# A change to a kernel

A Trainium2 kernel in Tile. Each change is traced through the code before it is run; then its result is given, and at the end why.

## The inputs

From the reference program:

~~~python
D_MODEL = 1024
BATCH = 1
SEQ = 1024
DEPTH = 1
DEC_BATCH = 8
DEC_SEQ = 4
PAST_LEN = 8192
PAGE_SIZE = 128
HEAD_DIM = 64
N_HEADS = D_MODEL // 128
N_KV_HEADS = 2
Q_GROUP = N_HEADS // N_KV_HEADS
WINDOW = 128
ATTN_WIDTH = N_HEADS * HEAD_DIM
KV_WIDTH = N_KV_HEADS * HEAD_DIM
SSM_WIDTH = D_MODEL // 2
GROUP_CH = 16
SSM_GROUPS = SSM_WIDTH // GROUP_CH
SSM_STATE = 64
D_FF = 4 * D_MODEL
IN_COLS = ATTN_WIDTH + 2 * KV_WIDTH + SSM_WIDTH + 2 * D_MODEL
EPS = 1e-6
DT_MIN = 0.001
DT_MAX = 0.1
NEG_INF = -1e30
kernel_name = "gated_s5_swa_sink_hybrid_step"
_drawn_inputs = setup_inputs
def setup_inputs(seed: int = 0) -> dict:
    key = jax.random.key(seed)
    ks = jax.random.split(key, 32)
    f32 = jnp.float32
    nrm = lambda k, shape, s: jax.random.normal(k, shape, f32) * s
    rows = min(WINDOW, PAST_LEN)
    L, G, P, GC = DEPTH, SSM_GROUPS, SSM_STATE, GROUP_CH
    n_idx = jnp.arange(P, dtype=f32)
    return {
        'x_prompt': nrm(ks[0], (BATCH, SEQ, D_MODEL), 1.0),
        'x_sample': nrm(ks[1], (DEC_BATCH, DEC_SEQ, D_MODEL), 1.0),
        'cache_k': nrm(ks[2], (L, DEC_BATCH, rows, N_KV_HEADS, HEAD_DIM), 1.0),
        'cache_v': nrm(ks[3], (L, DEC_BATCH, rows, N_KV_HEADS, HEAD_DIM), 1.0),
        'state_ssm_re': nrm(ks[4], (L, DEC_BATCH, G, P), 0.5),
        'state_ssm_im': nrm(ks[5], (L, DEC_BATCH, G, P), 0.5),
        'norm1_g': 1.0 + nrm(ks[6], (L, D_MODEL), 0.02),
        'w_in': nrm(ks[7], (L, D_MODEL, IN_COLS), D_MODEL ** -0.5),
        'b_gate': nrm(ks[8], (L, 2 * D_MODEL), 0.01),
        'q_norm_g': 1.0 + nrm(ks[9], (L, HEAD_DIM), 0.02),
        'k_norm_g': 1.0 + nrm(ks[10], (L, HEAD_DIM), 0.02),
        'attn_sinks': nrm(ks[11], (L, N_HEADS), 0.5),
        'lam_re': -0.5 + nrm(ks[12], (L, G, P), 0.01),
        'lam_im': math.pi * n_idx + nrm(ks[13], (L, G, P), 0.01),
        'log_step': jax.random.uniform(ks[14], (L, G), f32, math.log(DT_MIN), math.log(DT_MAX)),
        'b_re': nrm(ks[15], (L, G, P, GC), (2 * GC) ** -0.5),
        'b_im': nrm(ks[16], (L, G, P, GC), (2 * GC) ** -0.5),
        'c_re': nrm(ks[17], (L, G, GC, P), P ** -0.5),
        'c_im': nrm(ks[18], (L, G, GC, P), P ** -0.5),
        'd_skip': nrm(ks[19], (L, SSM_WIDTH), 1.0),
        'w_glu': nrm(ks[20], (L, SSM_WIDTH, SSM_WIDTH), SSM_WIDTH ** -0.5),
        'b_glu': nrm(ks[21], (L, SSM_WIDTH), 0.01),
        'w_attn_o': nrm(ks[22], (L, ATTN_WIDTH, D_MODEL), ATTN_WIDTH ** -0.5),
        'w_ssm_o': nrm(ks[23], (L, SSM_WIDTH, D_MODEL), SSM_WIDTH ** -0.5),
        'w_out': nrm(ks[24], (L, D_MODEL, D_MODEL), D_MODEL ** -0.5),
        'norm2_g': 1.0 + nrm(ks[25], (L, D_MODEL), 0.02),
        'w_up': nrm(ks[26], (L, D_MODEL, D_FF), D_MODEL ** -0.5),
        'w_down': nrm(ks[27], (L, D_FF, D_MODEL), D_FF ** -0.5),
    }
def setup_inputs(seed=0):
    import zlib
    import numpy as np
    out = dict(_drawn_inputs(seed))
    spreads = {}
    factors = {'b_gate': 27.57,
     'q_norm_g': 8.0,
     'attn_sinks': 26.107,
     'lam_re': 16.419,
     'b_glu': 58.028,
     'norm2_g': 3.163}
    for name, (base, spread) in spreads.items():
        noise = np.random.default_rng([zlib.crc32(name.encode()), seed]).standard_normal(out[name].shape)
        drawn = base * np.exp(spread * noise) if base else spread * noise
        out[name] = __import__('jax').numpy.asarray(drawn.astype(out[name].dtype))
    for name, factor in factors.items():
        out[name] = (out[name] * factor).astype(out[name].dtype)
    return out
~~~

## The kernel

This version passes the check below. Parts that the changes do not touch are left out, as marked.

~~~python
import math
from contextlib import ExitStack
import numpy as np
import concourse.bacc as bacc
import concourse.bass as bass
import concourse.tile as tile
from concourse import bass_utils, mybir
from concourse._compat import with_exitstack
F32 = mybir.dt.float32
F32R = mybir.dt.float32r
I32 = mybir.dt.int32
AF = mybir.ActivationFunctionType
# ... lines 13 to 15 left out
D = 1024
SEQ = 1024
NB = 8
NS = 4
T = SEQ + NB * NS
CH = T // 3
# ... lines 22 to 24 left out
NH = 8
NG = 32
P = 128
# ... lines 28 to 30 left out
TH = T // 2
# ... lines 32 to 50 left out
def trunk_kernel(ctx, tc, xt, wts, wff, pp_d, cp_d, g1_d, abias, sbias, ckt, cvr, ck_tail, cv_tail,
                 yt, kp, vp, hpr, kc_o, vc_o, kn_o, vn_o, hsr, hsi):
    nc = tc.nc
    mm_ = nc.tensor.matmul
    V = nc.vector
    A = nc.scalar
    G = nc.gpsimd
    chunks = [slice(c * CH, (c + 1) * CH) for c in range(3)]
    cpool = ctx.enter_context(tc.tile_pool(name="cpool", bufs=1))
    apool = ctx.enter_context(tc.tile_pool(name="apool", bufs=1))
    tpool = ctx.enter_context(tc.tile_pool(name="tpool", bufs=3))
    wpool = ctx.enter_context(tc.tile_pool(name="wpool", bufs=2))
    dpool = ctx.enter_context(tc.tile_pool(name="dpool", bufs=1, space=DRAM))
    def newT(name):
        return tpool.tile([P, T], F32, tag="T", name=name)
    def newT2(name, dt=F32):
        return tpool.tile([P, T], dt, tag="T2", name=name)
    g1 = cpool.tile([P, 8], F32, name="g1")
    nc.sync.dma_start(g1, g1_d)
    last = [None]
    def pin(d, after=True):
        if after and last[0]:
            tc.add_manual_dep(
                d.ins, last[0],
                mybir.DependencyInfo(mybir.DependencyClass.NoSync, mybir.DependencyReason.DATA),
                reason="load order",
            )
        last[0] = d.ins.name
    def follow(x, *names):
        for n in names:
            tc.add_manual_dep(
                x.ins, n,
                mybir.DependencyInfo(mybir.DependencyClass.NoSync, mybir.DependencyReason.DATA),
                reason="issue order",
            )
        return x.ins.name
    def in_turn(xs, *names):
        for x in xs:
            names = (follow(x, *names),)
# ... lines 90 to 94 left out
    def load_part(w, a, b, chain=True):
        (u, raw), whi, wlo = w
        s = slice(a, b)
        pin(nc.sync.dma_start(raw[:, s], wts[u, :, s]), chain)
        A.copy(whi[:, s], raw[:, s])
        V.tensor_sub(wlo[:, s], raw[:, s], whi[:, s].bitcast(F32))
    def load_unit(u, ahead=3000):
        w = open_unit(u)
        with tc.high_priority(offset=ahead):
            load_part(w, 0, 1024, not ahead)
# ... lines 105 to 107 left out
    def mm3(out, b, a, s, first, last):
        (wh, wl), (ah, al) = b, a
        mm_(out, wh, ah[:, s], start=first, stop=False)
        mm_(out, wh, al[:, s], start=False, stop=False)
        mm_(out, wl, ah[:, s], start=False, stop=last)
    def gemm_k(blocks, acts, ps):
        n = len(blocks)
        for i in range(n):
            for c in range(3):
                mm3(ps[c][:, :CH], blocks[i], acts[i], chunks[c], i == 0, i == n - 1)
    def gemm_c(blocks, acts, ps, c):
        n = len(blocks)
        for i in range(n):
            mm3(ps[:, :CH], blocks[i], acts[i], chunks[c], i == 0, i == n - 1)
    def rsqrt(pool, a, shape, tag):
        yi = pool.tile(shape, I32, tag="rs_i", name=f"{tag}_i")
        y = pool.tile(shape, F32, tag="rs_y", name=f"{tag}_y")
        t = pool.tile(shape, F32, tag="rs_t", name=f"{tag}_t")
        V.tensor_scalar(yi, a.bitcast(I32), 1, None, ALU.logical_shift_right)
        V.tensor_scalar(yi, yi, -1.0, 1597463007.0, ALU.mult, ALU.add)
        for it in range(3):
            src = yi.bitcast(F32) if it == 0 else y
            V.tensor_mul(t, src, src)
# ... lines 131 to 141 stand in the diff
        V.tensor_scalar(a[:32, 8:9], ss[:32, 8:9], EPS, None, ALU.add)
        y = rsqrt(pool, a, [P, 9], name)
        yh = pool.tile([P, 9], F32R, tag="rs_yh", name=f"{name}_yh")
        yl = pool.tile([P, 9], F32, tag="rs_yl", name=f"{name}_yl")
        V.tensor_copy(yh, y)
        V.tensor_sub(yl, y, yh.bitcast(F32))
        for d, v in zip(diag, (yh.bitcast(F32), yl)):
            V.tensor_mul(
                d[:, 0:SEQ].rearrange("p (b t) -> p b t", t=P),
                ident.unsqueeze(1).to_broadcast([P, 8, P]), v[:, 0:8].unsqueeze(2).to_broadcast([P, 8, P]),
            )
            V.tensor_scalar(d[:, SEQ:], ident[:, 0:32], v[:, 8:9], None, ALU.mult)
        for c in range(3):
            pb = new_ps(f"{name}_pb")
            for i, d in enumerate(diag):
                mm_(pb[:, :CH], ones1, d[:, chunks[c]], start=(i == 0), stop=(i == 1))
            A.copy(r[:, chunks[c]], pb[:, :CH])
# ... lines 159 to 164 left out
    x2_d = dpool.tile([8, P, T], F32, name="x2_d")
    h_d = dpool.tile([7, P, 16, TH], F32, name="h_d")
    t4_d = dpool.tile([4, P, TH], F32, name="t4_d")
    psx = ctx.enter_context(ExitStack())
    pp1 = psx.enter_context(tc.tile_pool(name="ps", bufs=3, space=PSUM))
    with ExitStack() as ph1:
        def mmt(name):
            return pp1.tile([P, 512], F32, tag="mm", name=name)
        def msa(name):
            return pp1.tile([P, 512], F32, tag="sa", bufs=2, name=name)
        def msb(name):
            return pp1.tile([P, 512], F32, tag="sb", bufs=2, name=name)
        def msc(name):
            return pp1.tile([P, 512], F32, tag="sc", bufs=1, name=name)
        phs = ExitStack()
        sp = phs.enter_context(tc.tile_pool(name="ssm", bufs=1))
# ... lines 181 to 183 left out
        for k in range(8):
            xr = newT(f"xr{k}") if k % 2 == 0 else newT2(f"xr{k}")
            g = g1[:, k : k + 1]
            for s in chunks if k == 0 else (slice(0, T),):
                pin(nc.sync.dma_start(xr[:, s], xt[k, :, s]))
                A.activation(hi8[:, k, s], xr[:, s], AF.Copy, scale=g)
                V.scalar_tensor_tensor(lo8[:, k, s], xr[:, s], g, hi8[:, k, s].bitcast(F32),
                                       ALU.mult, ALU.subtract)
# ... lines 192 to 196 left out
            xrs.append(xr)
        w2 = (
            (U_IN + 2, sp.tile([P, 1152], F32, tag="ut", bufs=2, name="wraw2")[:, :1024]),
            sp.tile([P, 1024], F32R, tag="wint", bufs=2, name="whi2"),
            sp.tile([P, 1024], F32R, tag="wint", bufs=2, name="wlo2"),
        )
        load_part(w2, 0, 1024)
        w01 = [w[1:] for w in w01] + [w2[1:], load_unit(U_IN + 3, ahead=0)]
        def sum_squares(acc, acc2):
            for k, xr in enumerate(xrs):
# ... lines 207 to 210 left out
                else:
                    A.activation(xr if k else acc, xr, AF.Square)
                    if k:
                        V.tensor_add(acc, acc, xr)
            V.tensor_add(acc, acc, acc2)
        cp = cpool.tile([P, CPW], F32, name="cp")
        pin(nc.sync.dma_start(cp, cp_d))
        def C(n, a=0, b=None):
            lo, hi = CP[n]
            return cp[:, lo + a : (hi if b is None else lo + b)]
        ident = C("ident")
        ones1 = cpool.tile([P, P], F32R, name="ones1")
        V.tensor_scalar(ones1, ident, 0.0, 1.0, ALU.mult, ALU.add)
        def evac_r(ps, dst, c):
            with tc.high_priority(offset=3000):
                V.tensor_mul(dst[:, chunks[c]], ps[:, :CH], r1[:, chunks[c]])
        def z_tile(m, dst):
            w = load_unit(U_IN + m)
            for c in range(3):
                ps = mmt(f"z{m}_{c}")
                gemm_c([blk(w, k) for k in range(8)], xacts, ps, c)
                evac_r(ps, dst, c)
        bh = cpool.tile([P, 20], F32, name="bh")
        def gate_tile(m):
            gs = newT2(f"gs{m}")
            z_tile(10 + m, gs)
            A.activation(gs, gs, AF.Tanh, bias=bh[:, m : m + 1], scale=0.5)
            nc.sync.dma_start(g_d[m], gs)
        with phs:
# ... lines 240 to 248 left out
            acc = sp.tile([P, 1152], F32, tag="wt2", name="ssq1")[:, :T]
            acc2 = sp.tile([P, 8, 136], F32, tag="yb", name="ssq1b").rearrange("p a b -> p (a b)")[:, :T]
            diag1 = [newT2(f"diag1{i}", F32R) for i in range(2)]
            sum_squares(acc, acc2)
            def by_time(ap, c=None):
                if c is None:
                    return ap[:, 0:SEQ].rearrange("p (j i) -> p j i", i=8)
                nt = CH if c < 2 else SEQ - 2 * CH
                return ap[:, c * CH : c * CH + nt].rearrange("p (j i) -> p j i", i=8)
            def u_tile(q, ps, scaled):
                un = (newT2 if scaled else newT)(f"un{q}")
                unv = un[:, 0:SEQ].rearrange("p (i j) -> p j i", i=8)
                with tc.high_priority(offset=3000):
                    for c in range(3):
                        nt = CH if c < 2 else SEQ - 2 * CH
                        j0 = c * CH // 8
                        o = unv[:, j0 : j0 + nt // 8, :]
                        pv = ps[c][:, :nt].rearrange("p (j i) -> p j i", i=8)
                        if scaled:
                            V.tensor_mul(o, pv, by_time(r1, c))
                        else:
                            A.copy(o, pv)
                    if scaled:
                        V.tensor_mul(un[:, SEQ:], ps[2][:, SEQ - 2 * CH : CH], r1[:, SEQ:])
                    else:
                        A.copy(un[:, SEQ:], ps[2][:, SEQ - 2 * CH : CH])
                return un
            u0 = [mmt(f"u0_{c}") for c in range(3)]
            u1 = [msa("u1_0"), msa("u1_1"), msc("u1_2")]
            for k in range(8):
                for ps, w in ((u0, w01[0]), (u1, w01[1])):
                    for c in range(3):
# ... lines 281 to 287 stand in the diff
            step = small([P, W])
            A.activation(step, Q("lst"), AF.Exp)
            lrs = small([P, W])
            V.tensor_mul(lrs, Q("lamr"), step)
            mag = small([P, W])
            A.activation(mag, lrs, AF.Exp)
            m8 = small([P, W])
            A.activation(m8, lrs, AF.Exp, scale=8.0)
            th = small([P, 2, W])
            V.tensor_mul(th[:, 0, :], Q("lami"), step)
            MAGIC = 12582912.0
            c1 = 6.28125
            c2 = float(np.float32(np.float64(2 * math.pi - 6.28125) // 2.0**-20 * 2.0**-20))
            c3 = float(np.float32(2 * math.pi - 6.28125 - c2))
            tn = small([P, W])
            def reduce2pi(a, n):
                V.tensor_scalar(n, a, 1.0 / (2 * math.pi), MAGIC, ALU.mult, ALU.add)
                V.tensor_scalar(n, n, -MAGIC, None, ALU.add)
                for cc in (c1, c2, c3):
                    V.scalar_tensor_tensor(a, n, -cc, a, ALU.mult, ALU.add)
            reduce2pi(th[:, 0, :], tn)
            V.tensor_scalar(th[:, 1, :], th[:, 0, :], 8.0, None, ALU.mult)
# ... lines 310 to 312 left out
            V.tensor_scalar(hx, thf, 0.5, None, ALU.mult)
# ... lines 314 to 318 left out
            V.tensor_scalar(sn, z, 1.0 / f(13), None, ALU.mult)
            V.tensor_scalar(cs, z, -1.0 / f(14), None, ALU.mult)
            for kk in (11, 9, 7, 5, 3):
                V.scalar_tensor_tensor(sn, sn, (-1.0) ** ((kk - 1) // 2) / f(kk), z, ALU.add, ALU.mult)
            for kk in (12, 10, 8, 6, 4, 2):
                V.scalar_tensor_tensor(cs, cs, (-1.0) ** (kk // 2) / f(kk), z, ALU.add, ALU.mult)
            V.scalar_tensor_tensor(sn, sn, 1.0, hx, ALU.add, ALU.mult)
            V.tensor_scalar(cs, cs, 1.0, None, ALU.add)
            sin2 = hx.rearrange("p (a g) -> p a g", a=2)
            cos2 = z.rearrange("p (a g) -> p a g", a=2)
            V.scalar_tensor_tensor(hx, sn, 2.0, cs, ALU.mult, ALU.mult)
            V.scalar_tensor_tensor(z, sn, -2.0, sn, ALU.mult, ALU.mult)
            V.tensor_scalar(z, z, 1.0, None, ALU.add)
# ... lines 332 to 351 left out
            def powers(E, t12, xr_, xi_, w, steps):
                for base, n in steps:
                    o = slice(base + 1, base + 1 + n)
# ... lines 355 to 363 left out
            G.tensor_scalar(Q("c2"), Q("c2"), -1.0, None, ALU.mult)
# ... lines 365 to 446 left out
            def stage1(q):
# ... lines 448 to 464 left out
                for h in range(2):
                    pt = msb(f"wtp{q}{h}")
# ... lines 467 to 516 left out
            def stage2(q, ut, s1o):
# ... lines 518 to 523 left out
                for hb in range(2):
                    pv = [msa(f"pv{q}{hb}{ri}") for ri in range(2)]
# ... lines 526 to 591 left out
            def u_full(q):
                ps = []
# ... lines 594 to 623 left out
        ap_ = qp.enter_context(tc.tile_pool(name="attn", bufs=1))
        q4 = ap_.tile([P, 4, T], F32, name="q4")
        kt = ap_.tile([P, T], F32, name="kt")
# ... lines 627 to 662 left out
        for c in range(3):
            pt = msb(f"rqp{c}")
# ... lines 665 to 674 left out
        for t_ in (4, 0, 1, 2, 3):
            z = kt if t_ == 4 else q4[:, t_, :]
            for c in range(3):
# ... lines 678 to 681 left out
                V.scalar_tensor_tensor(z[:, s], z[:, s], C("kg") if t_ == 4 else qg8, pb[:, :CH],
                                       ALU.mult, ALU.mult)
        nc.sync.dma_start(kp, kt[:, SEQ - WIN : SEQ])
        nc.sync.dma_start(vp, vt[:, SEQ - WIN : SEQ])
        nc.sync.dma_start(kn_o, kt[:, SEQ:])
        nc.sync.dma_start(vn_o, vt[:, SEQ:])
        vtok = ap_.tile([P, 8, P], F32, name="vtok")
        vnew = ap_.tile([32, P], F32, name="vnew")
        for c in range(3):
            pt = msb(f"vtp{c}")
            for b in range(4 * c, min(4 * c + 4, 9)):
                n = P if b < 8 else T - 1024
                nc.tensor.transpose(pt[:n, (b - 4 * c) * P : (b - 4 * c + 1) * P],
                                    vt[:, b * P : b * P + n], ident)
            if c < 2:
                A.copy(vtok[:, 4 * c : 4 * c + 4, :], pt.rearrange("p (b d) -> p b d", d=P))
            else:
                A.copy(vnew, pt[:32, :P])
        def sink_terms(mx, sk, n, name):
            nm = ap_.tile([P, n], F32, tag=f"nm{n}", bufs=2, name=f"nm{name}")
            V.tensor_scalar(nm, mx, -1.0, None, ALU.mult)
            es = ap_.tile([P, n], F32, tag=f"es{n}", bufs=2, name=f"es{name}")
            V.tensor_add(es, sk, nm)
            A.activation(es, es, AF.Exp)
            return nm, es
        sa_read = []
        def attn_scores(b):
# ... lines 709 to 711 left out
            st = ap_.tile([P, NH, 256], F32, tag="st", bufs=2, name=f"st{b}")
            mx = ap_.tile([P, NH], F32, tag="mx", bufs=2, name=f"mx{b}")
            ss = ap_.tile([P, NH], F32, tag="ss", bufs=2, name=f"ss{b}")
            for mp in range(2):
                mms = []
                pst = [msa(f"sc{b}{mp}{h}") for h in range(2)]
                for m2 in range(2):
                    m = 2 * mp + m2
                    for h in (1, 0):
                        hs_ = slice(64 * h, 64 * h + 64)
                        mms.append(mm_(pst[h][:, m2 * 256 : m2 * 256 + nk], q4[hs_, m, b * P : b * P + P],
                                       kt[hs_, k0 : k0 + nk], start=True, stop=True))
                in_turn(mms, *sa_read)
                for m2 in range(2):
                    for h in range(2):
                        hd = 4 * h + 2 * mp + m2
                        rd = V.tensor_tensor_reduce(
                            st[:, hd, :nk], pst[h][:, m2 * 256 : m2 * 256 + nk], ab[:, hd, bo : bo + nk],
                            1.0, C("sink", hd, hd + 1), ALU.add, ALU.max, mx[:, hd : hd + 1],
                        )
                sa_read[:] = [rd.ins.name]
            nm, es = sink_terms(mx, C("sink"), NH, f"{b}")
            for hd in range(NH):
                A.activation(st[:, hd, :nk], st[:, hd, :nk], AF.Exp, bias=nm[:, hd : hd + 1],
                             accum_out=ss[:, hd : hd + 1])
            return nk, st, ss, es
        def attn_out(b, nk, st, ss, es):
            V.tensor_add(ss, ss, es)
            V.reciprocal(ss, ss)
            for hd in range(NH):
                V.tensor_scalar(st[:, hd, :nk], st[:, hd, :nk], ss[:, hd : hd + 1], None, ALU.mult)
            pts = []
            for kb in range(nk // P):
                for h in range(2):
                    pt = msb(f"pt{b}{h}{kb}")
                    for m in range(4):
                        nc.tensor.transpose(pt[:, m * P : (m + 1) * P],
                                            st[:, 4 * h + m, kb * P : (kb + 1) * P], ident)
                    ptt = ap_.tile([P, 512], F32, tag="ptt", bufs=4, name=f"ptt{b}{h}{kb}")
                    cp_ = A.copy(ptt, pt)
                    pts.append((h, kb, ptt))
            po = msc(f"po{b}")
            mms = []
            nkb = nk // P
            for h, kb, ptt in reversed(pts):
                vb = (b - 1 + kb) if b else 0
                mms.append(mm_(po[64 * h : 64 * h + 64, :], vtok[:, vb, 64 * h : 64 * h + 64], ptt,
# ... lines 759 to 829 stand in the diff
        alo = apool.tile([P, 8, T], F32R, tag="Alo", name="a_lo")
        sacts = [(ahi[:, q, :], alo[:, q, :]) for q in range(4)]
        aacts = [(ahi[:, 4 + q, :], alo[:, 4 + q, :]) for q in range(4)]
        def split(hi, lo, src):
            A.copy(hi, src)
            V.tensor_sub(lo, src, hi.bitcast(F32))
        def nat(ap):
            return ap[:, 0:SEQ].rearrange("p (j i) -> p j i", i=8)
        def perm(ap):
            return ap[:, 0:SEQ].rearrange("p (i j) -> p j i", i=8)
        for q in range(4):
            gr = newT2(f"gr{q}")
# ... lines 842 to 844 left out
            split(h_[:, SEQ:], l_[:, SEQ:], gr[:, SEQ:])
        wg = None
        for m in range(4):
            if m % 2 == 0:
                wg = load_unit(U_GLU + m // 2)
            gr = newT2(f"gr2{m}")
            nc.sync.dma_start(gr, y_d[m])
            th = newT2(f"gth{m}")
            for c in range(3):
                ps = mmt(f"glu{m}_{c}")
                gemm_c([blk(wg, (m % 2) * 4 + k) for k in range(4)], aacts, ps, c)
                A.activation(th[:, chunks[c]], ps[:, :CH], AF.Tanh, bias=bh[:, 16 + m : 17 + m], scale=0.25)
            V.scalar_tensor_tensor(nat(th), nat(th), 1.0, perm(gr), ALU.add, ALU.mult)
            V.scalar_tensor_tensor(th[:, SEQ:], th[:, SEQ:], 1.0, gr[:, SEQ:], ALU.add, ALU.mult)
            split(*sacts[m], th)
        for m in range(4):
            split(ahi[:, 4 + m, :SEQ], alo[:, 4 + m, :SEQ], q4[:, m, :SEQ])
        split(ahi[:, 4:, SEQ:], alo[:, 4:, SEQ:], q4[:, :, SEQ:])
        qp.close()
    with ExitStack() as ph2:
        accp = ph2.enter_context(tc.tile_pool(name="accp", bufs=1))
        _mi = [0]
        def mmt2(name):
            i = _mi[0]
            _mi[0] += 1
            tag, n = (("mm", 3), ("sa", 2), ("mm", 3), ("sb", 2), ("mm", 3), ("sa", 2), ("sb", 2))[i % 7]
            return pp1.tile([P, 512], F32, tag=tag, bufs=n, name=name)
        def mst2(name):
            return pp1.tile([P, 512], F32, tag="sc", bufs=1, name=name)
        fwp = ph2.enter_context(tc.tile_pool(name="fwp", bufs=1))
        _wn = [0]
        raws = {}
        def prep_sums(u, pool, ahead=4000):
            with tc.high_priority(offset=ahead):
                def raw(i, held):
                    n = f"f{u}_{i}"
                    if held and pool is not None:
                        return pool.tile([P, 512], F32, tag="wh", bufs=4, name=n)
                    return fwp.tile([P, 512], F32, tag="wr", bufs=7, name=n)
# ... lines 884 to 892 left out
        def split_w(u, i, tags, ahead=4000):
            with tc.high_priority(offset=ahead):
# ... lines 895 to 897 left out
                w = (accp if tag[0] == "a" else wpool).tile([P, 2, 512], F32R, tag=tag, name=f"fw{u}_{i}")
                A.copy(w[:, 0], x)
                V.tensor_sub(w[:, 1], x, w[:, 0].bitcast(F32))
            return w
        with ExitStack() as phs:
            mxp = phs.enter_context(tc.tile_pool(name="mix", bufs=1))
            mhi = mxp.tile([P, 8, T], F32R, name="m_hi")
            mlo = mxp.tile([P, 8, T], F32R, name="m_lo")
            def ssm_o(m, w, early=False):
                ts_ = newT2(f"ts{m}")
                nc.sync.dma_start(ts_, g_d[8 + m])
                for c in range(3):
                    ps = pp1.tile([P, 512], F32, tag="mm", name=f"so{m}_{c}") if early else mmt2(f"so{m}_{c}")
# ... lines 911 to 914 left out
            def attn_o(m, w, ts_):
                ta = newT(f"ta{m}")
                nc.sync.dma_start(ta, g_d[m])
                for c in range(3):
                    s = chunks[c]
                    ps = mmt2(f"ao{m}_{c}")
# ... lines 921 to 950 left out
            sacc = newT2("ssq2")
            g2n = cpool.tile([P, 8], F32, name="g2n")
            V.tensor_scalar(g2n, C("g2"), -1.0, None, ALU.mult)
            SA = {0: 0, 6: 1, 3: 2, 1: 3}
            def fill(hi, lo, src, scale=None):
                if scale is None:
                    A.copy(hi, src)
                    V.tensor_sub(lo, src, hi.bitcast(F32))
                else:
                    A.activation(hi, src, AF.Copy, scale=scale)
                    V.scalar_tensor_tensor(lo, src, scale, hi.bitcast(F32), ALU.mult, ALU.subtract)
            def fill_a(r, j, src, scale=None):
                fill(sa_hi[:, SA[r], j], sa_lo[:, SA[r], j], src, scale)
            xbs = []
            for i, m in enumerate((0, 4, 1, 5, 2, 6, 3, 7)):
                j = m % 4
                w = load_unit(U_OUT + m)
                if m < 4:
                    x2 = xa = newT(f"x2_{m}")
                    q1 = newT(f"q1_{j}")
                else:
                    x2 = xb = accp.tile([P, T], F32, tag=f"a{j}", name=f"x2_{m}")
                    xbs.append(xb)
                nc.sync.dma_start(x2, xt[m])
                sq = newT2(f"sq2{m}") if i else sacc
# ... lines 976 to 978 left out
                for c in range(3):
                    s = chunks[c]
                    if i:
                        gemm_c([blk(w, k) for k in range(8)], macts, pss[c], c)
                    V.tensor_add(x2[:, s], x2[:, s], pss[c][:, :CH])
                    A.activation(sq[:, s], x2[:, s], AF.Square)
                    if i:
                        G.tensor_add(sacc[:, s], sacc[:, s], sq[:, s])
                nc.sync.dma_start(x2_d[m], x2)
                ga, gb, gan = C("g2", j, j + 1), C("g2", 4 + j, 5 + j), g2n[:, j : j + 1]
                t1, b22 = q1[:, :TH], q1[:, TH:]
                if m < 4:
                    fill_a(0, j, xa[:, :TH], ga)
                    G.tensor_add(t1, xa[:, :TH], xa[:, TH:])
                    fill_a(6, j, t1, ga)
                else:
                    q2 = newT2(f"q2_{j}")
                    t2, t3 = q2[:, :TH], q2[:, TH:]
                    with tc.high_priority(offset=40):
                        A.activation(b22, xb[:, TH:], AF.Copy, scale=gb)
                        V.scalar_tensor_tensor(t2, t1, gan, b22, ALU.mult, ALU.add)
                        fill_a(3, j, t2)
                    V.scalar_tensor_tensor(t3, xa[:, TH:], gan, b22, ALU.mult, ALU.add)
                    fill_a(1, j, t3)
                    V.scalar_tensor_tensor(t2, xb[:, :TH], gb, t2, ALU.mult, ALU.add)
# ... lines 1004 to 1007 left out
        with ExitStack() as phs:
            fp_ = phs.enter_context(tc.tile_pool(name="fpool", bufs=1))
            pp2 = phs.enter_context(tc.tile_pool(name="ps2", bufs=1, space=PSUM))
            sb_ = fp_.tile([P, 3, 2, 4, TH], F32R, name="slot_b")
            slots = [(sa_hi[:, SA[r]], sa_lo[:, SA[r]]) if r in SA else None for r in range(7)]
            for i, r in enumerate((2, 4, 5)):
                slots[r] = (sb_[:, i, 0], sb_[:, i, 1])
            def psd(tag, name):
                return pp2.tile([P, 2, 512], F32, tag=tag, name=name)
            def tmp(name):
                return fp_.tile([P, 2, TH], F32, tag="tm", bufs=3, name=name)
            def product(ps, w, r, start):
                ah, al = slots[r]
                for j in range(4):
                    wh, wl = [w[:, i, j * P : (j + 1) * P] for i in range(2)]
                    for c in range(2):
                        s = slice(c * TQ, (c + 1) * TQ)
                        o = ps[:, c, :TQ]
                        k = dict(skip_group_check=not start)
                        mm_(o, wh, ah[:, j, s], start=start and j == 0, stop=False, **k)
                        mm_(o, wh, al[:, j, s], start=False, stop=False, **k)
                        mm_(o, wl, ah[:, j, s], start=False, stop=j == 3, **k)
            def pv(ps):
                return ps[:, :, :TQ]
            def hv(ap):
                return ap.rearrange("p (c t) -> p c t", c=2)
            def quads(ta, tb):
# ... lines 1035 to 1046 stand in the diff
                    if item:
# ... lines 1048 to 1066 stand in the diff
                def ev(r, x):
                    if r == 0:
                        out(A.copy, c11, x)
                    elif r == 3:
                        out(A.copy, c21, x)
                    elif r == 6:
                        out(A.copy, c22, x)
                        out(A.copy, c12, x)
                    elif r == 1:
                        out(V.tensor_sub, c22, c22, x)
                    elif r == 2:
                        out(V.tensor_add, c11, c11, x)
                    elif r == 4:
# ... lines 1080 to 1082 left out
                def end():
                    for h in (h0, h1):
                        V.scalar_tensor_tensor(h, h, 0.0, r2, ALU.max, ALU.mult)
                        A.activation(h, h, AF.Square)
                    qc, qd = tmp(f"hc{p}"), tmp(f"hd{p}")
                    t1, t3, t2, t4 = qc[:, 0], qc[:, 1], qd[:, 0], qd[:, 1]
                    b11, b12, b21, b22 = h0[:, :TH], h0[:, TH:], h1[:, :TH], h1[:, TH:]
                    G.tensor_add(t1, b11, b12)
                    G.tensor_sub(t3, b22, b12)
                    G.tensor_sub(t2, b22, t1)
                    G.tensor_add(t4, t2, b21)
                    for r, x in enumerate((b11, t3, b21, t2, t4, b22, t1)):
                        nc.sync.dma_start(h_d[r, :, p, :], x)
# ... lines 1096 to 1120 stand in the diff
                    for r in rs:
                        hi, lo = slots[r]
                        for j in (0, 2):
                            s = slice(j, j + 2)
                            i = _sn[0] % 5
                            _sn[0] += 1
                            st = tmp(f"st{g}_{r}{j}") if i < 3 else newT2(f"st{g}_{r}{j}").rearrange(
                                "p (a t) -> p a t", a=2)
                            nc.sync.dma_start(st, h_d[r, :, 4 * g + j : 4 * g + j + 2, :])
                            A.copy(hi[:, s], st)
                            V.tensor_sub(lo[:, s], st, hi[:, s].bitcast(F32))
# ... lines 1132 to 1143 stand in the diff
                    out(V.tensor_tensor, c, c, x, op)
                    if final and g == 3:
                        s = slice(h * TH, (h + 1) * TH)
                        nc.sync.dma_start(yt[2 * mp + m, :, s], (y0, y1)[m][:, s])
                def ev(r, x):
                    if r == 0:
                        acc(c11, x, ALU.add, final=False)
                    elif r == 3:
                        acc(c21, x, ALU.subtract, final=False)
                    elif r == 6:
                        acc(c22, x, ALU.add, final=False)
                        acc(c12, x, ALU.subtract, final=False)
                    elif r == 1:
                        acc(c22, x, ALU.subtract, 1, 1)
                    elif r == 2:
                        acc(c11, x, ALU.add, 0, 0)
                    elif r == 4:
                        acc(c21, x, ALU.add, 1, 0)
                    else:
                        acc(c12, x, ALU.add, 0, 1)
                return dict(u=F_DN + n, ev=ev)
            for n in range(17):
                cur = None
                if n < 16:
                    cur = down_item(n)
                    if n % 4 == 0:
                        load_slots(n // 4, (0, 3, 6))
                    prep_sums(F_DN + n, fp_)
# ... lines 1172 to 1177 stand in the diff
    b = xs.reshape(NB, NS, D).transpose(1, 0, 2).reshape(NB * NS, D)
    return np.ascontiguousarray(np.concatenate([a, b], 0).T).reshape(8, P, T)
def _tiles(w, kt):
    k, n = w.shape
    return w.reshape(kt, P, n // P, P).transpose(2, 1, 0, 3)
def _head_order():
    idx = []
    for m in range(4):
        for h in (m, m + 4):
            idx.extend(range(h * HD, h * HD + HD))
    return np.array(idx)
def _pack_weights(w_in, w_glu, w_attn_o, w_ssm_o, w_out, w_up, w_down):
    ho = _head_order()
# ... lines 1191 to 1194 left out
    parts.append(_tiles(w_glu, 4).reshape(2, 2, P, 512).transpose(0, 2, 1, 3).reshape(2, P, 1024))
    wo = np.stack([_tiles(w, 4).reshape(4, 2, P, 512).transpose(0, 2, 1, 3) for w in (w_ssm_o, w_attn_o[ho])], 1)
    parts.append(wo.reshape(8, P, 1024))
    parts.append(_tiles(w_out, 8).reshape(8, P, 1024))
# ... lines 1199 to 1231 left out
def _pack_consts(g2, qg, kg, b_gate, b_glu, sinks):
# ... lines 1233 to 1236 left out
    put("ident", np.eye(P, dtype=np.float32))
    put("onesd", np.full((P, 1), 1.0 / D, np.float32))
# ... lines 1239 to 1247 left out
    put("g2", g2.reshape(8, P).T)
# ... lines 1249 to 1255 left out
def _bias_tables():
# ... lines 1257 to 1265 left out
    kb = np.concatenate([np.repeat(np.arange(NB), P), np.tile(np.arange(NB), NS)])[None, :]
# ... lines 1267 to 1269 left out
    sb = np.stack([
# ... lines 1271 to 1273 left out
def kernel(**inputs):
    a = {k: np.asarray(v) for k, v in inputs.items()}
    L = {k: v[0] for k, v in a.items() if not k.startswith("x_")}
    ab, sb = _bias_tables()
# ... lines 1278 to 1311 left out
    yt, kp, vp, hp, kc, vc, kn, vn, hsr, hsi = [np.asarray(r[f"out_{i}_dram"]) for i in range(len(out_shapes))]
# ... lines 1313 to 1327 left out
~~~

## The check

Each version is built for the chip and then run in the instruction-level simulator with its race detector on. The run must end, and the outputs must be finite and agree with the reference within bounds. A version can fail by a data race, a semaphore race, a deadlock, NaN or inf, wrong values, a read of memory that it has not written, or a refusal by the build. The simulator fills memory that was never written with NaN and refuses most reads of bytes that still belong to an earlier tile. Tile gives a tile its slot at its first write; tiles of one tag take their slots in the order in which the code first writes them, while other ready work may be reordered; a deadlock over slots is found when the kernel is built.

## Change 1, to the kernel above

~~~diff
--- before.py
+++ after.py
@@ -131,11 +131,13 @@
             V.scalar_tensor_tensor(t, t, -0.5, a, ALU.mult, ALU.mult)
             V.scalar_tensor_tensor(y, t, 1.5, src, ALU.add, ALU.mult)
         return y
-    def token_rsqrt_bcast(pool, new_ps, acc, diag, r, name):
+    def token_sums(new_ps, acc, name):
         ss = new_ps(f"{name}_ss")
         for b in range(9):
             n = P if b < 8 else T - 1024
             mm_(ss[:n, b : b + 1], acc[:, b * P : b * P + n], C("onesd"), start=True, stop=True)
+        return ss
+    def token_rsqrt_bcast(pool, new_ps, ss, diag, r, name):
         a = pool.tile([P, 9], F32, tag="rs_a", name=f"{name}_a")
         V.memset(a, 1.0)
         V.tensor_scalar(a[:, 0:8], ss[:, 0:8], EPS, None, ALU.add)
@@ -281,7 +283,7 @@
                         mm3(ps[c][:, :CH], blk(w, k), xacts[k], chunks[c], k == 0, k == 7)
             un01 = [u_tile(0, u0, False), u_tile(1, u1, False)]
             r1 = newT("r1")
-            token_rsqrt_bcast(cpool, msb, acc, diag1, r1, "n1")
+            token_rsqrt_bcast(cpool, msb, token_sums(msb, acc, "n1"), diag1, r1, "n1")
             V.tensor_scalar(bh, cp[:, CP["bg"][0] : CP["bl"][1]], 0.5, None, ALU.mult)
             W = 48
             sgn = Q("sgn")
@@ -759,71 +761,74 @@
                                start=(kb == nkb - 1), stop=(kb == 0)))
             in_turn(mms, cp_.ins.name)
             V.tensor_copy(q4[:, :, b * P : b * P + P], po.rearrange("p (m t) -> p m t", t=P))
+        def attn_sample():
+            kall = newT("kall")
+            nc.sync.dma_start(kall[:, :1024], ckt)
+            V.tensor_copy(kall[:, 1024:], kt[:, SEQ:])
+            vc = ap_.tile([P, NB, P], F32, name="vc")
+            nc.sync.dma_start(vc, cvr)
+            qs = ap_.tile([P, 4, 32], F32, name="qs")
+            V.tensor_copy(qs, q4[:, :, SEQ:])
+            halves = (slice(0, 64), slice(64, 128))
+            sbs = [ap_.tile([P, T], F32, tag="sb", bufs=2, name=f"sb{h}") for h in range(2)]
+            ssts = [newT(f"sst{h}") for h in range(2)]
+            mxs = [ap_.tile([P, 3], F32, tag="smx", bufs=2, name=f"smx{h}") for h in range(2)]
+            ptbs = [ap_.tile([P, 9, P], F32, tag="ptb", bufs=2, name=f"ptb{h}") for h in range(2)]
+            for h in range(2):
+                nc.sync.dma_start(sbs[h], sbias[h])
+            for c in range(3):
+                s = chunks[c]
+                pst = [msa(f"ssc{h}{c}") for h in range(2)]
+                mms = []
+                for h in (1, 0):
+                    hs_ = halves[h]
+                    mms.append(mm_(pst[h][:, :CH], qs[hs_, :, :].rearrange("p m t -> p (m t)"), kall[hs_, s],
+                                   start=True, stop=True))
+                in_turn(mms, *sa_read)
+                for h in range(2):
+                    mx = mxs[h]
+                    rd = V.tensor_tensor_reduce(
+                        ssts[h][:, s], pst[h][:, :CH], sbs[h][:, s], 1.0,
+                        C("ssink", h, h + 1) if c == 0 else mx[:, c - 1 : c], ALU.add, ALU.max, mx[:, c : c + 1],
+                    )
+                sa_read[:] = [rd.ins.name]
+            for h in range(2):
+                sst, mx, ptb = ssts[h], mxs[h], ptbs[h]
+                nm, es = sink_terms(mx[:, 2:3], C("ssink", h, h + 1), 1, f"s{h}")
+                ss = ap_.tile([P, 1], F32, tag="sss", bufs=2, name=f"sss{h}")
+                A.activation(sst, sst, AF.Exp, bias=nm, accum_out=ss)
+                V.tensor_add(ss, ss, es)
+                V.reciprocal(ss, ss)
+                V.tensor_scalar(sst, sst, ss, None, ALU.mult)
+                for c in range(3):
+                    pt = msb(f"spt{h}{c}")
+                    for kb in range(4 * c, min(4 * c + 4, 9)):
+                        n = P if kb < 8 else 32
+                        nc.tensor.transpose(pt[:n, (kb - 4 * c) * P : (kb - 4 * c + 1) * P],
+                                            sst[:, kb * P : kb * P + n], ident)
+                    if c < 2:
+                        A.copy(ptb[:, 4 * c : 4 * c + 4, :], pt.rearrange("p (b t) -> p b t", t=P))
+                    else:
+                        A.copy(ptb[:32, 8, :], pt[:32, :P])
+            po = msc("pos")
+            mms = []
+            for kb in range(9):
+                for h in range(2):
+                    hs_ = halves[h]
+                    if kb < 8:
+                        mms.append(mm_(po[hs_, :P], vc[:, kb, hs_], ptbs[h][:, kb, :],
+                                       start=(kb == 0), stop=False))
+                    else:
+                        mms.append(mm_(po[hs_, :P], vnew[:, hs_], ptbs[h][:32, kb, :], start=False, stop=True))
+            in_turn(mms)
+            V.tensor_copy(q4[:, :, SEQ:], po[:, :P].rearrange("p (m t) -> p m t", t=32))
         prev = attn_scores(0)
         for b in range(8):
             nxt = attn_scores(b + 1) if b < 7 else None
             attn_out(b, *prev)
+            if b == 3:
+                attn_sample()
             prev = nxt
-        kall = newT("kall")
-        nc.sync.dma_start(kall[:, :1024], ckt)
-        V.tensor_copy(kall[:, 1024:], kt[:, SEQ:])
-        vc = ap_.tile([P, NB, P], F32, name="vc")
-        nc.sync.dma_start(vc, cvr)
-        qs = ap_.tile([P, 4, 32], F32, name="qs")
-        V.tensor_copy(qs, q4[:, :, SEQ:])
-        halves = (slice(0, 64), slice(64, 128))
-        sbs = [ap_.tile([P, T], F32, tag="sb", bufs=2, name=f"sb{h}") for h in range(2)]
-        ssts = [newT(f"sst{h}") for h in range(2)]
-        mxs = [ap_.tile([P, 3], F32, tag="smx", bufs=2, name=f"smx{h}") for h in range(2)]
-        ptbs = [ap_.tile([P, 9, P], F32, tag="ptb", bufs=2, name=f"ptb{h}") for h in range(2)]
-        for h in range(2):
-            nc.sync.dma_start(sbs[h], sbias[h])
-        for c in range(3):
-            s = chunks[c]
-            pst = [msa(f"ssc{h}{c}") for h in range(2)]
-            mms = []
-            for h in (1, 0):
-                hs_ = halves[h]
-                mms.append(mm_(pst[h][:, :CH], qs[hs_, :, :].rearrange("p m t -> p (m t)"), kall[hs_, s],
-                               start=True, stop=True))
-            in_turn(mms, *sa_read)
-            for h in range(2):
-                mx = mxs[h]
-                rd = V.tensor_tensor_reduce(
-                    ssts[h][:, s], pst[h][:, :CH], sbs[h][:, s], 1.0,
-                    C("ssink", h, h + 1) if c == 0 else mx[:, c - 1 : c], ALU.add, ALU.max, mx[:, c : c + 1],
-                )
-            sa_read[:] = [rd.ins.name]
-        for h in range(2):
-            sst, mx, ptb = ssts[h], mxs[h], ptbs[h]
-            nm, es = sink_terms(mx[:, 2:3], C("ssink", h, h + 1), 1, f"s{h}")
-            ss = ap_.tile([P, 1], F32, tag="sss", bufs=2, name=f"sss{h}")
-            A.activation(sst, sst, AF.Exp, bias=nm, accum_out=ss)
-            V.tensor_add(ss, ss, es)
-            V.reciprocal(ss, ss)
-            V.tensor_scalar(sst, sst, ss, None, ALU.mult)
-            for c in range(3):
-                pt = msb(f"spt{h}{c}")
-                for kb in range(4 * c, min(4 * c + 4, 9)):
-                    n = P if kb < 8 else 32
-                    nc.tensor.transpose(pt[:n, (kb - 4 * c) * P : (kb - 4 * c + 1) * P],
-                                        sst[:, kb * P : kb * P + n], ident)
-                if c < 2:
-                    A.copy(ptb[:, 4 * c : 4 * c + 4, :], pt.rearrange("p (b t) -> p b t", t=P))
-                else:
-                    A.copy(ptb[:32, 8, :], pt[:32, :P])
-        po = msc("pos")
-        mms = []
-        for kb in range(9):
-            for h in range(2):
-                hs_ = halves[h]
-                if kb < 8:
-                    mms.append(mm_(po[hs_, :P], vc[:, kb, hs_], ptbs[h][:, kb, :],
-                                   start=(kb == 0), stop=False))
-                else:
-                    mms.append(mm_(po[hs_, :P], vnew[:, hs_], ptbs[h][:32, kb, :], start=False, stop=True))
-        in_turn(mms)
-        V.tensor_copy(q4[:, :, SEQ:], po[:, :P].rearrange("p (m t) -> p m t", t=32))
         for m in range(NGATE0, 16):
             gate_tile(m)
         ahi = apool.tile([P, 8, T], F32R, tag="Ahi", name="a_hi")
@@ -1035,12 +1040,13 @@
                 return [hv(t[:, h * TH : (h + 1) * TH]) for t in (ta, tb) for h in range(2)]
             W6 = ("whi", "wlo", "wraw")
             W10 = ("whi", "wlo", "wraw", "a0", "a1", "whi", "wlo", "wraw", "a2", "a3")
-            order = ((0, 0), (1, 1), (1, 2), (0, 3), (1, 4), (1, 5), (0, 6))
+            steady = ((0, 0), (1, 1), (1, 2), (0, 3), (1, 4), (1, 5), (0, 6))
             banks = {0: "X", 1: "C", 2: "Y", 3: "X", 4: "C", 5: "D", 6: "X"}
             def out(f, *a):
                 with tc.high_priority(offset=8000):
                     f(*a)
-            def step(n, first, second, tags, ahead=4000):
+            cps = {}
+            def step(n, first, second, tags, ahead=4000, order=steady, between={}, late=None):
                 ws = {}
                 for side, r in order:
                     item = (first, second)[side]
@@ -1048,19 +1054,22 @@
                         ws[r] = split_w(item["u"], r, tags, ahead)
                 xy = ("A", "B") if n % 2 == 0 else ("B", "A")
                 tag = {"X": xy[0], "Y": xy[1], "C": "C", "D": "D"}
-                ps = {}
+                ps = cps
                 for side, r in order:
                     item = (first, second)[side]
                     if not item:
                         continue
+                    if r in between:
+                        between[r]()
                     k = banks[r]
                     start = r not in (3, 4, 6)
                     if start:
                         ps[k] = psd(tag[k], f"{k}{n}")
                     product(ps[k], ws[r], r, start)
-                    item["ev"](r, pv(ps[k]))
-                if second and second.get("end"):
-                    second["end"]()
+                    if r != late:
+                        item["ev"](r, pv(ps[k]))
+                if late is not None:
+                    second["ev"](late, pv(ps[banks[late]]))
             def up_item(p):
                 h0, h1 = newT(f"h{p}_0"), newT2(f"h{p}_1")
                 c11, c12, c21, c22 = quads(h0, h1)
@@ -1096,25 +1105,45 @@
                 return dict(u=F_UP + p, ev=ev, end=end)
             for j in range(4):
                 fill(slots[2][0][:, j], slots[2][1][:, j], xbs[j][:, :TH], C("g2", 4 + j, 5 + j))
+            for j in range(4):
+                fill(slots[5][0][:, j], slots[5][1][:, j], xbs[j][:, TH:], C("g2", 4 + j, 5 + j))
             t4s = [tmp(f"t4_{i}") for i in range(2)]
             for j in range(4):
                 t4 = t4s[j // 2][:, j % 2]
                 nc.sync.dma_start(t4, t4_d[j])
                 fill(slots[4][0][:, j], slots[4][1][:, j], t4)
-            for j in range(4):
-                fill(slots[5][0][:, j], slots[5][1][:, j], xbs[j][:, TH:], C("g2", 4 + j, 5 + j))
+            accs = {}
+            def load_acc(m):
+                a = accp.tile([P, T], F32, tag=f"a{m}", name=f"y{m}") if m < 4 else (
+                    newT if m < 7 else newT2)(f"y{m}")
+                nc.sync.dma_start(a, x2_d[m])
+                accs[m] = a
+            nss = []
+            def ps_d(n):
+                return psd("D", n)[:, 0, :]
+            def sums2():
+                nss.append(token_sums(ps_d, sacc, "n2"))
+            def norm2():
+                dg = [tmp(f"diag2{i}").rearrange("p a t -> p (a t)").bitcast(F32R) for i in range(2)]
+                token_rsqrt_bcast(cpool, ps_d, nss[0], dg, r2, "n2")
             prev = None
             for p in range(16):
                 cur = up_item(p)
                 if p:
                     prep_sums(F_UP + p, fp_)
-                step(p, cur, prev, W6 if p in (0, 15) else W10, 4000 if p else 1000)
                 if p == 0:
+                    step(p, cur, cur, W6, 1000, ((0, 0), (0, 3), (1, 1), (0, 6)), {3: sums2}, 1)
                     r2 = newT2("r2")
-                    dg = [tmp(f"diag2{i}").rearrange("p a t -> p (a t)").bitcast(F32R) for i in range(2)]
-                    token_rsqrt_bcast(cpool, lambda n: psd("D", n)[:, 0, :], sacc, dg, r2, "n2")
+                elif p == 1:
+                    step(p, cur, prev, W10, 4000, steady[:1] + steady[2:], {4: norm2})
+                else:
+                    step(p, cur, prev, W10 if p < 13 else W6)
+                if p:
+                    prev["end"]()
+                if p >= 13:
+                    load_acc(p - 13)
                 prev = cur
-            accs = {}
+            load_acc(3)
             _sn = [0]
             def load_slots(g, rs):
                 with tc.high_priority(offset=1500):
@@ -1132,12 +1161,9 @@
             def down_item(n):
                 g, mp = n // 4, n % 4
                 if g == 0:
-                    for i in range(2):
-                        m = 2 * mp + i
-                        a = accp.tile([P, T], F32, tag=f"a{m}", name=f"y{m}") if m < 4 else (
-                            newT if m < 7 else newT2)(f"y{m}")
-                        nc.sync.dma_start(a, x2_d[m])
-                        accs[m] = a
+                    for m in (2 * mp, 2 * mp + 1):
+                        if m not in accs:
+                            load_acc(m)
                 y0, y1 = accs[2 * mp], accs[2 * mp + 1]
                 c11, c12, c21, c22 = quads(y0, y1)
                 def acc(c, x, op, m=0, h=0, final=True):
@@ -1172,6 +1198,8 @@
                 if n % 4 == 1:
                     load_slots(n // 4, (1, 2, 4, 5))
                 step(16 + n, cur, prev, W6)
+                if n == 0:
+                    prev["end"]()
                 prev = cur
 def _token_major_to_feature(xp, xs):
     a = xp.reshape(SEQ, D)
~~~

### Trace

1. The hunks in order.
 - `token_sums` is cut out of `token_rsqrt_bcast`, which now takes `ss`.
 - The n1 call passes `token_sums(msb, acc, "n1")`.
 - The sample attention becomes `attn_sample()`, called after `attn_out(3, ...)`. It uses T, msa/msb/msc and `q4[:, :, SEQ:]`.
 - `step` gains `order`, `between`, `late`, and one persistent dict `cps`. `end` leaves `step`.
 - The slot 5 fill moves ahead of t4.
 - `load_acc`, `ps_d`, `sums2`, `norm2` are new.
 - Step 0 runs products 0, 3, 1, 6; step 1 omits product 1 and runs `norm2` before product 4.
 - W6 starts at p=13, and y0..y3 load early into a0..a3.
 - `down_item` skips loaded tiles, and n=0 calls `prev["end"]()`.

2. The n1 split. The argument is evaluated first, so nine matmuls into `n1_ss` precede `V.memset(a, 1.0)`. Columns 0..7 receive 128 rows, column 8 receives 1056-1024 = 32 rows. The reads are `ss[:, 0:8]` and `ss[:32, 8:9]`, exactly the written bytes. `ss` and then the three `pb` share tag sb with two slots, and `ss` is dead after `a`. Nothing changes in effect.

3. Does the moved `attn_sample` read anything not yet ready? It reads `kt[:, SEQ:]`, `q4[:, :, SEQ:]`, `vnew`, `ckt`, `cvr`, `sbias`. `kt` and `q4` are finished by the loop over `t_`, and `vnew` by the vtok loop, both above the score loop. Its write is `V.tensor_copy(q4[:, :, SEQ:], ...)`, columns 1024..1055. Scores for block 7 read columns 896..1023, so the later blocks never touch those columns. The readers of the sample columns are the splits after the gates.

4. Ordering inside it. At b=3 the code has already issued `attn_scores(4)`, so `sa_read` names its last reduce. The sample chains its matmuls behind that and leaves its own reduce in `sa_read`; scores(5) follow it. The edges run forward in code order, so they form no cycle. The tiles st and ss of block 4 stay live across the call. The sample uses smx, sss, nm1, es1, ptb and sb, none of which is st, mx or ss. `pos` takes the single sc slot after `po3`, whose reader is the copy into `q4`, and `po4` comes after `pos`.

5. T slots in the sample: kall, sst0 and sst1 are live together and T has three slots. `r1 = newT("r1")` is also a T tile, and the later `gate_tile` reads it in `evac_r`. Can this deadlock? If r1 still holds its slot, sst1 needs it released. Its remaining readers shown are the gates, which use w_in units, `xacts`, the mm banks and T2 tiles. No gate operand comes from the attention blocks. The gates are ready work that may run earlier and end r1's life, after which sst1 gets a slot. The same holds if blocks 5 to 7 also stand behind `sa_read`, since no gate waits on them. The lines setting `NGATE0` are left out; with no remaining gate r1 is already dead. Either way there is no cycle.

6. Step 0 by hand. `first` and `second` are both item 0. Splits are 0, 3, 1, 6, the same order as the products, four tiles over six W6 buffers.
 - r=0: `X0` in tag A, start; `c11 = P0`.
 - r=3: `sums2` first, into D (`n2_ss`), then accumulate on X; `c21 = P0+P3`.
 - r=1: `C0` in tag C, start; its evacuation is held by `r != late`.
 - r=6: accumulate on X; `c22` and `c12` are copied.
 - After the loop: `second["ev"](late, ...)` does `c22 -= P1`.

 Would the subtraction precede the copy that initialises c22? The `late` branch stands after the loop, so c22 is written first. Slot 1 was filled by `fill_a(1, j, t3)` in the mix loop. The raw for product 1 is made by lines that are left out; its previous reader was step 1, so using it earlier only shortens its hold.

7. Step 1 by hand: order (0,0),(1,2),(0,3),(1,4),(1,5),(0,6).
 - r=0 starts `X1` in tag B; r=2 starts `Y1` in tag A, after X0's readers.
 - r=3 adds to X1.
 - r=4 has `start` False and uses `ps["C"]`. Would a fresh dict raise a key error? `ps = cps` outlives the call, so it is C0 holding P1.

 The PSUM page says a matmul without the first flag adds where the written bit is set. P1's matmuls set those bits, and no other tile took tag C since, so the bank becomes P1+P4 as in the steady order. The read by ev(1) precedes the add in code, and Tile orders the write after the read.

8. `norm2` in D: `n2_ss` is read by two V instructions, then three `n2_pb` tiles take D in turn, each ended by its `A.copy`. `D1` of r=5 comes last. No PE work between needs D, so D does not close a cycle. `sacc` is complete before `sums2`, because its adds stand in the mix loop.

9. T2 slots around r2. First writes: h0_1 (ev 3, step 0), h1_1 (ev 3, step 1), r2 (`norm2`, after that r=3). sacc dies at `sums2`. Three tiles, three slots. h2_1 in step 2 needs h0_1, freed by `end(0)`, which stands after step 1 and reads r2 after its copy. `r2 = newT2("r2")` runs after step 0, before `norm2` is called, so the name is bound.
 The tm tag: t4_0, t4_1, diag20, diag21, hc0, hd0 over three slots. diag21 waits for the first t4's fill, which depends on nothing later; hc0 and hd0 follow in turn.

10. Middle trips. At p=2 steady order resumes: r=1 starts a fresh C after ev(4) of step 1, X2 takes A after Y1. Every start replaces its key in `cps`; r=3 and r=6 use the X begun in the same step, r=4 the C begun by r=1. At n=16 `first` is None, and 1, 2, 4, 5 still start C, Y, D properly.

11. The accp tags. The last W10 step is p=12; steps 13, 14, 15 use W6. `load_acc(p - 13)` puts y0, y1, y2 in a0, a1, a2 after those steps, and y3 follows the loop. Weights in a0..a3 are read no later than step 12, so each slot frees with no wait on later work. `[P, T]` is the size x2_4..7 already had there. `x2_d[m]` was stored in the mix loop. `down_item` then loads only 4..7, in T and T2 as before. W6 gives seven splits over six buffers: the seventh waits for an early product, and splits and products share an order.

12. `end` calls. For p=1..15 `prev["end"]()` follows the step finishing items 0..14; item 15 ends after step 16 at n=0. `load_slots(0, (0, 3, 6))` before it overwrites slots whose up products are done; item 15 still uses 1, 2, 4, 5, reloaded at n=1. Thus h_d column 15 is written well before group 3 loads. Slot 5's earlier fill reads `xbs[j]`, still live, and only reorders independent work.

13. Weighing: no fault survives. The riskiest new access is product 4 of step 1 accumulating on C0 from step 0, closed by `ps = cps` and by step 1 dropping (1,1). The next is the T slot demand of the moved sample, closed by the gates' independence from attention. The left-out weight lines and scheduling pressure leave some doubt. The forecast is that the version will pass.

Verdict before the run: it passes the check (chance of passing: 83 in 100).

### Result

The version passed the check. It also gave the right result on a Trainium2 chip.

## Why change 1 passed

A near version read memory that it had not written, or went out of bounds:

~~~text
RuntimeError: Attempt to read data for sbuf tensor h0_1_6259 (id: 474) accessed memory that's potentially conflicting with
  - sq27_6123 (line 67, id: 468)
~~~

From that version to this one:

~~~diff
--- before.py
+++ after.py
@@ -1047,5 +1047,5 @@
                     f(*a)
             cps = {}
-            def step(n, first, second, tags, ahead=4000, order=steady, between={}):
+            def step(n, first, second, tags, ahead=4000, order=steady, between={}, late=None):
                 ws = {}
                 for side, r in order:
@@ -1067,5 +1067,8 @@
                         ps[k] = psd(tag[k], f"{k}{n}")
                     product(ps[k], ws[r], r, start)
-                    item["ev"](r, pv(ps[k]))
+                    if r != late:
+                        item["ev"](r, pv(ps[k]))
+                if late is not None:
+                    second["ev"](late, pv(ps[banks[late]]))
             def up_item(p):
                 h0, h1 = newT(f"h{p}_0"), newT2(f"h{p}_1")
@@ -1130,5 +1133,5 @@
                     prep_sums(F_UP + p, fp_)
                 if p == 0:
-                    step(p, cur, cur, W6, 1000, ((0, 0), (0, 3), (1, 1), (0, 6)), {3: sums2})
+                    step(p, cur, cur, W6, 1000, ((0, 0), (0, 3), (1, 1), (0, 6)), {3: sums2}, 1)
                     r2 = newT2("r2")
                 elif p == 1:
~~~

The easiest place to break was step 0, which runs products 0, 3, 1, 6 with item 0 on both sides. For r=1, `ev` does `out(V.tensor_sub, c22, c22, x)`, a read-modify-write. The first write of `c22` is `out(A.copy, c22, x)` at r=6, which now comes after product 1.

The near version called `item["ev"](r, pv(ps[k]))` straight after every product. So it subtracted from a `c22` that nothing had written. `quads(h0, h1)` puts `c22` in the second half of the `newT2` tile, `h0_1`. That half still held bytes of `sq27`, an earlier tile of tag T2. The message names exactly this pair, `h0_1_6259` and `sq27_6123`. The rule is the checker's: most reads of bytes of an earlier tile before the new tile writes them are refused, this `V.tensor_sub` among them.

The passing version passes `late=1`. `if r != late:` skips that evacuation, and `second["ev"](late, pv(ps[banks[late]]))` runs it after the loop, when r=6 has written `c22`. Bank C is still untouched then. Product 4 of step 1 later adds to it through `ps = cps`. In the old kernel, item 0's r=6 came in step 0 and its r=1 in step 1, which gave the same order.

By the code, the near version's later copy would also have erased P1 from `c22` (not run).

The trace in hindsight. Step 6 decided it: it asked whether the subtraction precedes the copy that initialises c22, and closed it with the `late` branch after the loop. The near run confirms that this was a real risk. Step 13 ranks the carried C bank as riskiest instead; step 7 closes that one by `ps = cps`.

One statement is false. Step 10 says "1, 2, 4, 5 still start C, Y, D"; by `start = r not in (3, 4, 6)` only 1, 2 and 5 start, and 4 adds to C.

Step 5 rested partly on the left-out `NGATE0` lines, and steps 6 and 11 on left-out weight lines. The pass settles for this build that the moved sample and the early y tiles cause no slot deadlock. The chip run also gave the right result.

To carry over. When a change reorders products that are evacuated into shared output tiles, check for each output part that its initialising copy still comes before every read-modify-write of it.
